# A change to a kernel

A Trainium2 kernel in Tile for eight cores. Each change is traced through the code before it is run; then its result is given, and at the end why.

## The inputs

From the reference program:

~~~python
D_MODEL = 1024
BATCH = 1
SEQ = 512
DEPTH = 1
MLA_HEADS = 8
MLA_NOPE_DIM = 64
MLA_ROPE_DIM = 32
MLA_V_DIM = 64
MLA_Q_RANK = 256
MLA_KV_RANK = 128
MOBA_HEADS = 8
MOBA_HEAD_DIM = 64
MOBA_BLOCK = 256
MOBA_TOPK = 3
MOBA_Q_CHUNK = 32
D_FF = 4 * D_MODEL
ROPE_THETA = 10000.0
NORM_EPS = 1e-6
Q_BLOCK = 128
NEG_INF = -1e30
MLA_WIDTH = MLA_HEADS * MLA_V_DIM
MOBA_WIDTH = MOBA_HEADS * MOBA_HEAD_DIM
MIX_WIDTH = MLA_WIDTH + MOBA_WIDTH
IN_COLS = MLA_Q_RANK + MLA_KV_RANK + MLA_ROPE_DIM + 3 * MOBA_WIDTH
kernel_name = 'hymba_mla_moba_sandwich_layer'
_drawn_inputs = setup_float32
def setup_float32(seed: int = 0) -> dict:
    key = jax.random.key(0)
    ks = jax.random.split(key, 14)
    def nrm(k, shape, scale):
        return jax.random.normal(k, shape, jnp.float32) * scale
    def gain(k, n):
        return 1.0 + 0.05 * jax.random.normal(k, (DEPTH, n), jnp.float32)
    return {
        'x': nrm(ks[0], (BATCH, SEQ, D_MODEL), 1.0),
        'attn_pre_g': gain(ks[1], D_MODEL),
        'w_in': nrm(ks[2], (DEPTH, D_MODEL, IN_COLS), D_MODEL ** -0.5),
        'mla_q_norm_g': gain(ks[3], MLA_Q_RANK),
        'w_mla_q_up': nrm(ks[4], (DEPTH, MLA_Q_RANK, MLA_HEADS * (MLA_NOPE_DIM + MLA_ROPE_DIM)), MLA_Q_RANK ** -0.5),
        'mla_kv_norm_g': gain(ks[5], MLA_KV_RANK),
        'w_mla_kv_up': nrm(ks[6], (DEPTH, MLA_KV_RANK, MLA_HEADS * (MLA_NOPE_DIM + MLA_V_DIM)), MLA_KV_RANK ** -0.5),
        'w_out': nrm(ks[7], (DEPTH, MIX_WIDTH, D_MODEL), MIX_WIDTH ** -0.5),
        'attn_post_g': gain(ks[8], D_MODEL),
        'mlp_pre_g': gain(ks[9], D_MODEL),
        'w_up': nrm(ks[10], (DEPTH, D_MODEL, D_FF), D_MODEL ** -0.5),
        'w_down': nrm(ks[11], (DEPTH, D_FF, D_MODEL), D_FF ** -0.5),
        'mlp_post_g': gain(ks[12], D_MODEL),
    }
def setup_float32(seed=0):
    import zlib
    import numpy as np
    out = dict(_drawn_inputs(seed))
    spreads = {}
    factors = {}
    for name, (base, spread) in spreads.items():
        noise = np.random.default_rng([zlib.crc32(name.encode()), seed]).standard_normal(out[name].shape)
        drawn = base * np.exp(spread * noise) if base else spread * noise
        out[name] = __import__('jax').numpy.asarray(drawn.astype(out[name].dtype))
    for name, factor in factors.items():
        out[name] = (out[name] * factor).astype(out[name].dtype)
    return out
def setup_inputs():
    return {k: jnp.asarray(v).astype(jnp.bfloat16) for k, v in setup_float32(0).items()}
~~~

## The kernel

This version passes the check below. Lines that stand in the diff are not repeated here, as marked.

~~~python
import math
import ml_dtypes
import numpy as np
import concourse.bass as bass
from concourse import mybir
BF = mybir.dt.bfloat16
F32 = mybir.dt.float32
ACT = mybir.ActivationFunctionType
ALU = mybir.AluOpType
AX = mybir.AxisListType
GROUPS = [list(range(8))]
EPS = 1e-6
S, D = 512, 1024
def input_shard_spec():
    eight = ("core_a", "core_b", "hbm")
    return {
        "x": (None, eight, None),
        "w_mla_q_up": (None, None, eight),
        "w_mla_kv_up": (None, None, eight),
        "w_up": (None, None, eight),
        "w_down": (None, eight, None),
    }
def _tables():
    bf = ml_dtypes.bfloat16
    ident = np.eye(128, dtype=np.float32)
    q = np.arange(128)
    mask_n = np.where(q[None, :] <= q[:, None], 0.0, -1e30).astype(np.float32)
    mask_t = mask_n.T.copy()
    rot = np.zeros((128, 128), np.float32)
    for base in (0, 64):
        for i in range(32):
            rot[base + 32 + i, base + i] = -1.0
            rot[base + i, base + 32 + i] = 1.0
    pos = np.arange(S, dtype=np.float32)
    def angles(half):
        inv = (1.0 / (np.float32(10000.0) ** (np.arange(half, dtype=np.float32) / np.float32(half)))).astype(np.float32)
        return pos[:, None] * inv[None, :]
    a64 = angles(32)
    a32 = angles(16)
    p = np.arange(128)
    cosq = np.cos(a64)[:, p % 32].T
    sinq = np.sin(a64)[:, p % 32].T
    tabm = np.concatenate([np.cos(a32)[:, np.arange(32) % 16].T, np.sin(a32)[:, np.arange(32) % 16].T]).astype(bf)
    sel = np.zeros((128, 64), np.float32)
    for k in range(128):
        for h in range(2):
            sel[k, h * 32 + h * 16 + k % 16] = 1.0
    small = np.concatenate([mask_n, mask_t, rot, sel], axis=1).astype(bf)
    rope = np.concatenate([cosq, sinq], axis=1).astype(bf)
    pa = np.arange(128)
    ha, qa, aa = pa // 64, (pa // 16) % 4, pa % 16
# ... lines 52 to 59 stand in the diff
    kr = np.zeros((8, 64, 64), np.float32)
    for r in range(8):
        for t in range(64):
            tok = 64 * r + t
            c, s = np.cos(a32[tok]), np.sin(a32[tok])
            kr[r, t] = np.concatenate([c, c, -s, s])
    return ident.astype(bf), small, rope, tabm, f32, hsel.astype(bf), kr
def kernel(tc, ins, outs):
    nc = tc.nc
    PE, DVE, SC, GP, SP = nc.tensor, nc.vector, nc.scalar, nc.gpsimd, nc.sync
    ET = mybir.EngineType
    out = outs[0][0]
    names = ("ident", "small", "rope", "tabm", "f32", "hsel", "kr")
    ident_d, small_d, rope_d, tabm_d, f32_d, hsel_d, kr_d = (
        nc.inline_tensor(a, name="t_" + n) for n, a in zip(names, _tables())
    )
    def after(inst, earlier):
        tc.add_manual_dep(
            inst.ins,
            earlier.ins.name,
            mybir.DependencyInfo(mybir.DependencyClass.Sync, mybir.DependencyReason.DATA),
            reason="keep the DMA engines free for the exchange",
        )
    with tc.sbuf_pool(name="sb", bufs=1) as sb, tc.psum_pool(name="ps", bufs=8) as ps:
        def T(name, shape, dt=BF):
            return sb.tile(shape, dt, name=name)
        def bank(dt=F32):
            return ps.tile([128, 1024 if dt == BF else 512], dt, name="bank", tag="bank")
        uTo = T("uTo", [128, 8, 64])
        uTg = [T(f"uTg{i}", [128, 8, 4, 64]) for i in range(2)]
        cTo = T("cTo", [128, 4, 64])
        cTg = T("cTg", [128, 8, 4, 64])
# ... lines 92 to 105 stand in the diff
            def exchange(dst, src, **pattern):
                sem = next(sems)
                inc = cc.remote_dma_broadcast_einops(dst, src, remote_sem=sem, **pattern)
                trigger = cc.last_trigger
                cc.wait_inc(sem, inc, acquire=[dst])
# ... lines 111 to 136 stand in the diff
            GP.dma_start(out=g12[10:11, :], in_=ins["mla_kv_norm_g"][0].rearrange("(k p) -> k p", p=128))
            GP.dma_start(out=g12[0:8, :], in_=ins["mlp_pre_g"][0].rearrange("(k p) -> k p", p=128))
            gp2 = T("gp2", [2, 1024])
            GP.dma_start(out=gp2[:, 0:512], in_=ins["attn_post_g"][0].rearrange("(h f) -> h f", h=2))
            GP.dma_start(out=gp2[:, 512:1024], in_=ins["mlp_post_g"][0].rearrange("(h f) -> h f", h=2))
            hsel = T("hsel", [2, 256])
            GP.dma_start(out=hsel[:], in_=hsel_d[:, :])
            epst = T("epst", [128, 1], F32)
            DVE.memset(epst[:], EPS)
            lat = T("lat", [64, 512])
            DVE.memset(lat[:, 384:512], 0.0)
            qT = [T(f"qT{h}", [128, 512]) for h in range(2)]
            kT = [T(f"kT{h}", [128, 512]) for h in range(2)]
            va = [T(f"va{h}", [128, 4, 65]) for h in range(2)]
            dk = [96, 64]
            scale = [96.0**-0.5, 64.0**-0.5]
# ... lines 153 to 179 stand in the diff
                    gT0[:, 4 * i : 4 * i + 4].unsqueeze(2).broadcast_to([128, 4, 64]),
# ... lines 181 to 288 stand in the diff
            lnl = T("lnl", [64, 2], F32)
            SC.activation(lnl[:], ssl[:], ACT.Ln, bias=epst[0:64])
            rl = T("rl", [64, 2], F32)
            SC.activation(rl[:], lnl[:], ACT.Exp, scale=-0.5)
            krr = T("krr", [64, 64], F32)
            DVE.tensor_tensor(krr[:, 0:32], lps[0:64, 384:416], krt[:, 0:32], ALU.mult)
            DVE.tensor_tensor(krr[:, 32:48], lps[0:64, 400:416], krt[:, 32:48], ALU.mult)
# ... lines 296 to 309 stand in the diff
                cTo[:],
                ltp[:, 0:256].rearrange("p (j t) -> p j t", j=4),
                gT1[:, 8:12].unsqueeze(2).broadcast_to([128, 4, 64]),
# ... lines 313 to 318 stand in the diff
                for t in range(2):
# ... lines 320 to 362 stand in the diff
            DVE.tensor_copy(mixT[:].rearrange("p s t -> p (s t)"), xps[:, 0:512])
            sent_m = exchange(mixR[:], mixT[:], rearrange="R p S t -> S p R t")
            wdn = T("wdn", [128, 4, 1024])
            wdn_d = ins["w_down"][0].rearrange("(k p) c -> p k c", p=128)
            for i in range(2):
                d = SP.dma_start(out=wdn[:, 2 * i : 2 * i + 2], in_=wdn_d[:, 2 * i : 2 * i + 2])
                if i == 0:
                    after(d, sent_m)
            gpost = []
            for n in range(2):
                gps = bank()
                PE.matmul(gps[:], hsel[:, 128 * n : 128 * n + 128], gp2[:, 512 * n : 512 * n + 512], start=True, stop=True)
                g = T(f"gpost{n}", [128, 512])
                SC.activation(g[:], gps[:], ACT.Copy)
                gpost.append(g)
            yps = bank()
            for r in range(8):
                for h in range(2):
                    PE.matmul(
                        yps[64 * h : 64 * h + 64, :], mixR[:, r, :], wo[:, r, 512 * h : 512 * h + 512], start=r == 0, stop=r == 7
                    )
            ss1 = T("ss1", [128, 1], F32)
            SC.activation(junk[:, 0:512], yps[:], ACT.Square, accum_out=ss1[:])
            ty = T("ty", [128, 512], F32)
            DVE.tensor_tensor(ty[:], yps[:], gpost[0][:], ALU.mult)
            mps1 = bank()
# ... lines 389 to 451 stand in the diff
                for h in range(2):
                    PE.matmul(
                        fps[lo:hi, :], sel[h], yR[q][:, 512 * h : 512 * h + 512], start=h == 0, stop=h == 1, tile_position=(0, lo)
                    )
                ss = T(f"ssf{q}", [128, 1], F32)
                SC.activation(junk[lo:hi, 0:512], fps[lo:hi, :], ACT.Square, scale=r2b[lo:hi], accum_out=ss[lo:hi])
                t = T(f"tf{q}", [128, 512], F32)
                DVE.scalar_tensor_tensor(t[lo:hi, :], fps[lo:hi, :], r2b[lo:hi], gpost[1][lo:hi, :], ALU.mult, ALU.mult)
                return ss, t
            def finish(q, ss, t):
                lo, hi = 32 * q, 32 * q + 32
                mps = bank()
                PE.matmul(mps[lo:hi, 0:1], pair_b[lo:hi, lo:hi], ss[lo:hi], start=True, stop=True)
                r = rsq(f"f{q}", mps[lo:hi, 0:1], lo, hi)
                DVE.scalar_tensor_tensor(oB[q][lo:hi, :], t[lo:hi, :], r[lo:hi], h1b[lo:hi, :], ALU.mult, ALU.add)
                exchange(oG[q][lo:hi], oB[q][lo:hi, :], repeat="R p f -> S p R f")
# ... lines 468 to 482 stand in the diff
~~~

## The check

Each version is built for the chip and then run in the instruction-level simulator with its race detector on. The run must end, and the outputs must be finite and agree with the reference within bounds. A version can fail by a data race, a semaphore race, a deadlock, NaN or inf, wrong values, a read of memory that it has not written, or a refusal by the build. The simulator fills memory that was never written with NaN and refuses most reads of bytes that still belong to an earlier tile. Tile gives a tile its slot at its first write; tiles of one tag take their slots in the order in which the code first writes them, while other ready work may be reordered; a deadlock over slots is found when the kernel is built.

## Change 1, to the kernel above

~~~diff
--- before.py
+++ after.py
@@ -52,8 +52,8 @@
     qb, hb, ab = pa // 32, (pa // 16) % 2, pa % 16
     pair_a = ((qa[:, None] == qa[None, :]) & (aa[:, None] == aa[None, :])) / 1024.0
     pair_b = ((qb[:, None] == qb[None, :]) & (ab[:, None] == ab[None, :])) / 1024.0
-    perm = (ha[:, None] == hb[None, :]) & (qa[:, None] == qb[None, :]) & (aa[:, None] == ab[None, :])
-    f32 = np.concatenate([pair_a, pair_b, perm], axis=1).astype(np.float32)
+    pair_ab = ((qa[:, None] == qb[None, :]) & (aa[:, None] == ab[None, :])) / 1024.0
+    f32 = np.concatenate([pair_a, pair_b, pair_ab], axis=1).astype(np.float32)
     hsel = np.zeros((2, 256), np.float32)
     hsel[ha, pa] = 1.0
     hsel[hb, 128 + pa] = 1.0
@@ -92,14 +92,14 @@
         mixT = T("mixT", [128, 8, 64])
         mixR = T("mixR", [128, 8, 64])
         u2To = T("u2To", [128, 8, 64])
-        u2Tg = [T(f"u2Tg{i}", [128, 8, 4, 64]) for i in range(2)]
+        u2Tg = [T(f"u2Tg{i}", [128, 8, 2, 64]) for i in range(4)]
         yP = [T(f"yP{i}", [128, 1024]) for i in range(4)]
         yR = [T(f"yR{i}", [128, 1024]) for i in range(4)]
         oB = [T(f"oB{i}", [128, 512]) for i in range(4)]
         oG = [T(f"oG{i}", [128, 8, 512]) for i in range(4)]
-        shared = [uTg[0], uTg[1], cTg, mixR, u2Tg[0], u2Tg[1], *yR, *oG]
+        shared = [uTg[0], uTg[1], cTg, mixR, *u2Tg, *yR, *oG]
         with (
-            tc.collective(replica_groups=GROUPS, shared_outs=[t[:] for t in shared], sems=14) as cc,
+            tc.collective(replica_groups=GROUPS, shared_outs=[t[:] for t in shared], sems=18) as cc,
             tc.manual_schedule(engines={ET.PE, ET.SP}),
         ):
             sems = iter(cc.sems)
@@ -111,26 +111,21 @@
                 return trigger
             xn = T("xn", [64, 1024])
             SP.dma_start(out=xn[:], in_=ins["x"][0])
-            g8 = T("g8", [8, 128])
-            SC.dma_start(out=g8[:], in_=ins["attn_pre_g"][0].rearrange("(k p) -> k p", p=128))
             ident_t = T("ident", [128, 128])
             SC.dma_start(out=ident_t[:], in_=ident_d[:, :])
             ident = ident_t[:]
+            g8 = T("g8", [8, 128])
+            SC.dma_start(out=g8[:], in_=ins["attn_pre_g"][0].rearrange("(k p) -> k p", p=128))
             SC.preload_act_table_set("natural_log_exp_and_others")
-            pid = SP.partition_id()
             w_in = ins["w_in"][0].rearrange("(k p) c -> p k c", p=128)
             wlat = T("wlat", [128, 8, 416])
+            for i in range(2):
+                SP.dma_start(out=wlat[:, 4 * i : 4 * i + 4], in_=w_in[:, 4 * i : 4 * i + 4, 0:416])
+            pid = SP.partition_id()
             wqk = T("wqk", [128, 8, 128])
             wv = T("wv", [128, 8, 64])
             SP.dma_start(out=wqk[:, :, 0:64], in_=w_in[:, :, bass.ds(pid * 64 + 416, 64)])
             SP.dma_start(out=wqk[:, :, 64:128], in_=w_in[:, :, bass.ds(pid * 64 + 928, 64)])
-            small = T("small", [128, 448])
-            SP.dma_start(out=small[:], in_=small_d[:, :])
-            mask_n, mask_t, rotm = (small[:, 128 * i : 128 * i + 128] for i in range(3))
-            sel = [small[:, 384:416], small[:, 416:448]]
-            rope = T("rope", [128, 1024])
-            SP.dma_start(out=rope[:], in_=rope_d[:, :])
-            cosq, sinq = rope[:, 0:512], rope[:, 512:1024]
             g12 = T("g12", [12, 128])
             DVE.memset(g12[:], 1.0)
             GP.dma_start(out=g12[8:10, :], in_=ins["mla_q_norm_g"][0].rearrange("(k p) -> k p", p=128))
@@ -153,27 +148,33 @@
             for h in range(2):
                 DVE.memset(kT[h][dk[h] : dk[h] + 1, :], 1.0)
                 DVE.memset(va[h][:, :, 64:65], 1.0)
-            junk = T("junk", [128, 1024], F32)
-            junk2 = T("junk2", [128, 512], F32)
+            junk = T("junk", [128, 512], F32)
+            junk2 = T("junk2", [64, 512], F32)
             gps0 = bank(BF)
             PE.transpose(gps0[:, 0:8], g8[:], ident[0:8, 0:8])
             gT0 = T("gT0", [128, 8], F32)
             DVE.tensor_copy(gT0[:], gps0[:, 0:8])
-            def rsq(name, ms, lo=0, hi=128, power=-0.5):
+            def rsq(name, ms, lo=0, hi=128, power=-0.5, bias=None):
                 ln = sb.tile([128, 1], F32, name=f"ln_{name}")
-                SC.activation(ln[lo:hi], ms, ACT.Ln, bias=epst[lo:hi])
+                SC.activation(ln[lo:hi], ms, ACT.Ln, bias=epst[lo:hi] if bias is None else bias)
                 r = sb.tile([128, 1], F32, name=f"r_{name}")
                 SC.activation(r[lo:hi], ln[lo:hi], ACT.Exp, scale=power)
                 return r
-            ss0 = T("ss0", [64, 1], F32)
-            SC.activation(junk[0:64, :], xn[:], ACT.Square, scale=1.0 / 32.0, accum_out=ss0[:])
-            r0 = rsq("0", ss0[:], 0, 64)
-            u0 = T("u0", [64, 1024])
+            ss0 = T("ss0", [64, 3], F32)
+            SC.activation(junk[0:64, :], xn[:, 0:512], ACT.Square, scale=1.0 / 32.0, accum_out=ss0[:, 0:1])
+            DVE.scalar_tensor_tensor(
+                junk2[:], xn[:, 512:1024], 1.0 / 1024.0, xn[:, 512:1024], ALU.mult, ALU.mult, accum_out=ss0[:, 1:2]
+            )
+            DVE.tensor_scalar(ss0[:, 2:3], ss0[:, 1:2], EPS, None, ALU.add)
+            r0 = rsq("0", ss0[:, 0:1], 0, 64, bias=ss0[:, 2:3])
+            diag = T("diag", [64, 64])
+            DVE.tensor_scalar(diag[:], ident[0:64, 0:64], r0[0:64], None, ALU.mult)
             for i in range(2):
-                DVE.tensor_scalar(u0[:, 512 * i : 512 * i + 512], xn[:, 512 * i : 512 * i + 512], r0[0:64], None, ALU.mult)
-                tp = bank(BF)
+                tp = bank()
                 for k in range(4):
-                    PE.transpose(tp[:, 64 * k : 64 * k + 64], u0[:, 512 * i + 128 * k : 512 * i + 128 * k + 128], ident[0:64, 0:64])
+                    PE.matmul(
+                        tp[:, 64 * k : 64 * k + 64], xn[:, 512 * i + 128 * k : 512 * i + 128 * k + 128], diag[:], start=True, stop=True
+                    )
                 DVE.tensor_tensor(
                     uTo[:, 4 * i : 4 * i + 4],
                     tp[:, 0:256].rearrange("p (k t) -> p k t", k=4),
@@ -181,108 +182,32 @@
                     ALU.mult,
                 )
                 sent_u = exchange(uTg[i][:], uTo[:, 4 * i : 4 * i + 4], repeat="R p k t -> S p R k t")
-            first = SP.dma_start(out=wv[:], in_=w_in[:, :, bass.ds(pid * 64 + 1440, 64)])
+            krt = T("krt", [64, 64], F32)
+            first = SP.dma_start(out=krt[:], in_=kr_d[bass.ds(pid, 1), :, :])
             after(first, sent_u)
-            for i in range(2):
-                SP.dma_start(out=wlat[:, 4 * i : 4 * i + 4], in_=w_in[:, 4 * i : 4 * i + 4, 0:416])
-            krt = T("krt", [64, 64], F32)
-            SP.dma_start(out=krt[:], in_=kr_d[bass.ds(pid, 1), :, :])
+            SP.dma_start(out=wv[:], in_=w_in[:, :, bass.ds(pid * 64 + 1440, 64)])
+            rope = T("rope", [128, 1024])
+            SP.dma_start(out=rope[:], in_=rope_d[:, :])
+            cosq, sinq = rope[:, 0:512], rope[:, 512:1024]
+            small = T("small", [128, 448])
+            SP.dma_start(out=small[:], in_=small_d[:, :])
+            mask_n, mask_t, rotm = (small[:, 128 * i : 128 * i + 128] for i in range(3))
+            sel = [small[:, 384:416], small[:, 416:448]]
             wqu = T("wqu", [128, 2, 128])
             SP.dma_start(out=wqu[:, :, 0:96], in_=ins["w_mla_q_up"][0].rearrange("(k p) c -> p k c", p=128))
             wkvu = T("wkvu", [128, 128])
             SP.dma_start(out=wkvu[:], in_=ins["w_mla_kv_up"][0])
             tabm = T("tabm", [128, 512])
-            SP.dma_start(out=tabm[64:128, :], in_=tabm_d[:, :])
-            f32c = T("f32c", [128, 384], F32)
-            SP.dma_start(out=f32c[:], in_=f32_d[:, :])
-            pair_a, pair_b, perm = (f32c[:, 128 * i : 128 * i + 128] for i in range(3))
-            xo = T("xo", [128, 512])
-            for h in range(2):
-                SP.dma_start(out=xo[64 * h : 64 * h + 64, :], in_=ins["x"][0][:, 512 * h : 512 * h + 512])
-            qps = bank()
+            SP.dma_start(out=tabm[64:96, :], in_=tabm_d[0:32, :])
+            tabs = T("tabs", [128, 512])
+            SP.dma_start(out=tabs[64:96, :], in_=tabm_d[32:64, :])
+            lps = bank()
             for k in range(8):
-                PE.matmul(qps[:], wqk[:, k, :], uTg[k // 4][:, :, k % 4, :], start=k == 0, stop=k == 7)
-            qraw = T("qraw", [128, 512])
-            SC.activation(qraw[:], qps[:], ACT.Copy)
-            t1 = T("t1", [128, 512])
-            t2 = T("t2", [128, 512])
-            DVE.tensor_tensor(t1[:], qps[:], cosq, ALU.mult)
-            vps = bank()
-            for k in range(8):
-                PE.matmul(vps[0:64, :], wv[:, k, :], uTg[k // 4][:, :, k % 4, :], start=k == 0, stop=k == 7)
-                if k == 2:
-                    rps = bank()
-                    PE.matmul(rps[:], rotm, qraw[:], start=True, stop=True)
-                    DVE.tensor_tensor(t2[:], rps[:], sinq, ALU.mult)
-                    DVE.tensor_tensor(qT[1][0:64, :], t1[0:64, :], t2[0:64, :], ALU.add)
-                    DVE.tensor_tensor(kT[1][0:64, :], t1[64:128, :], t2[64:128, :], ALU.add)
-            def v_tiles(h, src, lo):
-                vT = T(f"vT{h}", [128, 512])
-                SC.activation(vT[lo : lo + 64, :], src, ACT.Copy)
-                def transposes():
-                    vtp = bank(BF)
-                    for q in range(4):
-                        PE.transpose(
-                            vtp[:, 64 * q : 64 * q + 64], vT[lo : lo + 64, 128 * q : 128 * q + 128], ident[lo : lo + 64, lo : lo + 64]
-                        )
-                    DVE.tensor_copy(va[h][:, :, 0:64], vtp[:, 0:256].rearrange("p (q d) -> p q d", q=4))
-                return transposes
-            v1_transposes = v_tiles(1, vps[0:64, :], 0)
-            GP.tensor_scalar(wqu[:, :, 96:112], wqu[:, :, 80:96], -1.0, None, ALU.mult)
-            GP.tensor_copy(wqu[:, :, 112:128], wqu[:, :, 64:80])
-            onat = T("onat", [128, 4, 128])
-            class Head:
-                def __init__(self, h):
-                    self.h, self.K = h, dk[h]
-                    self.nm = T(f"nm{h}", [128, 4])
-                    self.b, self.p = [None] * 4, [None] * 4
-                    self.rec = T(f"rec{h}", [128, 4], F32)
-                    self.ops = None
-                def scores(self, i):
-                    h, K, n = self.h, self.K, 128 * (i + 1)
-                    b = self.b[i] = bank()
-                    PE.matmul(b[:, 0:n], qT[h][0:K, n - 128 : n], kT[h][0:K, 0:n], start=True, stop=False)
-                    PE.matmul(b[:, n - 128 : n], ident, mask_n, start=False, stop=True)
-                    DVE.tensor_reduce(self.nm[:, i : i + 1], b[:, 0:n], AX.X, ALU.max, negate=True)
-                def probs(self, i):
-                    h, K, n, b = self.h, self.K, 128 * (i + 1), self.b[i]
-                    q = slice(n - 128, n)
-                    PE.matmul(b[K : K + 1, 0:128], self.nm[:, i : i + 1], ident, start=True, stop=True)
-                    SC.activation(qT[h][K : K + 1, q], b[K : K + 1, 0:128], ACT.Copy)
-                    for j in range(i + 1):
-                        k = slice(128 * j, 128 * j + 128)
-                        PE.matmul(b[:, k], kT[h][0 : K + 1, k], qT[h][0 : K + 1, q], start=True, stop=j < i)
-                    PE.matmul(b[:, q], ident, mask_t, start=False, stop=True)
-                    p = self.p[i] = T(f"pT{h}{i}", [128, n])
-                    SC.activation(p[:], b[:, 0:n], ACT.Exp, scale=scale[h])
-                def values(self, i):
-                    h = self.h
-                    if self.ops is None:
-                        self.ops = bank()
-                    o = self.ops[:, 65 * i : 65 * i + 65]
-                    for j in range(i + 1):
-                        PE.matmul(o, self.p[i][:, 128 * j : 128 * j + 128], va[h][:, j, :], start=j == 0, stop=j == i)
-                def normalize(self, lo, hi):
-                    h = self.h
-                    ov = self.ops[:, 0:260].rearrange("p (i d) -> p i d", i=4)[:, lo:hi]
-                    DVE.reciprocal(self.rec[:, lo:hi], ov[:, :, 64])
-                    DVE.tensor_tensor(
-                        onat[:, lo:hi, 64 * h : 64 * h + 64],
-                        ov[:, :, 0:64],
-                        self.rec[:, lo:hi].unsqueeze(2).broadcast_to([128, hi - lo, 64]),
-                        ALU.mult,
-                    )
-            moba, mla = Head(1), Head(0)
-            for i in (3, 2, 1, 0):
-                moba.scores(i)
-            v1_transposes()
-            lps = bank()
-            def latents(lo, hi):
-                for k in range(lo, hi):
-                    PE.matmul(lps[0:64, 0:416], uTo[:, k, :], wlat[:, k, :], start=k == 0, stop=k == 7)
-            latents(0, 4)
-            moba.probs(3)
-            latents(4, 8)
+                PE.matmul(lps[0:64, 0:416], uTo[:, k, :], wlat[:, k, :], start=k == 0, stop=k == 7)
+            gps1 = bank(BF)
+            PE.transpose(gps1[:, 0:12], g12[:], ident[0:12, 0:12])
+            gT1 = T("gT1", [128, 12], F32)
+            DVE.tensor_copy(gT1[:], gps1[:, 0:12])
             ssl = T("ssl", [64, 2], F32)
             SC.activation(junk[0:64, 0:256], lps[0:64, 0:256], ACT.Square, scale=1.0 / 16.0, accum_out=ssl[:, 0:1])
             SC.activation(junk[0:64, 0:128], lps[0:64, 256:384], ACT.Square, scale=128.0**-0.5, accum_out=ssl[:, 1:2])
@@ -296,14 +221,13 @@
             DVE.tensor_tensor(krr[:, 48:64], lps[0:64, 384:400], krt[:, 48:64], ALU.mult)
             DVE.tensor_tensor(lat[:, 448:480], krr[:, 0:32], krr[:, 32:64], ALU.add)
             DVE.tensor_scalar(lat[:, 0:256], lps[0:64, 0:256], rl[:, 0:1], None, ALU.mult)
-            DVE.tensor_scalar(lat[:, 256:384], lps[0:64, 256:384], rl[:, 1:2], None, ALU.mult)
-            moba.probs(2)
-            moba.values(3)
+            SC.activation(lat[:, 256:384], lps[0:64, 256:384], ACT.Copy, scale=rl[:, 1:2])
+            qps = bank()
+            def project_qk(lo, hi):
+                for k in range(lo, hi):
+                    PE.matmul(qps[:], wqk[:, k, :], uTg[k // 4][:, :, k % 4, :], start=k == 0, stop=k == 7)
+            project_qk(0, 6)
             ltp = bank(BF)
-            gps1 = bank(BF)
-            PE.transpose(gps1[:, 0:12], g12[:], ident[0:12, 0:12])
-            gT1 = T("gT1", [128, 12], F32)
-            DVE.tensor_copy(gT1[:], gps1[:, 0:12])
             for j in range(4):
                 PE.transpose(ltp[:, 64 * j : 64 * j + 64], lat[:, 128 * j : 128 * j + 128], ident[0:64, 0:64])
             DVE.tensor_tensor(
@@ -313,6 +237,12 @@
                 ALU.mult,
             )
             sent_c = exchange(cTg[:], cTo[:], repeat="R p k t -> S p R k t")
+            project_qk(6, 8)
+            qraw = T("qraw", [128, 512])
+            SC.activation(qraw[:], qps[:], ACT.Copy)
+            t1 = T("t1", [128, 512])
+            t2 = T("t2", [128, 512])
+            DVE.tensor_tensor(t1[:], qps[:], cosq, ALU.mult)
             wo = T("wo", [128, 8, 1024])
             wo_d = ins["w_out"][0].rearrange("(t r p) d -> t p r d", t=2, p=64)
             for i in range(2):
@@ -320,43 +250,149 @@
                     d = SP.dma_start(out=wo[64 * t : 64 * t + 64, 4 * i : 4 * i + 4], in_=wo_d[t, :, 4 * i : 4 * i + 4])
                     if i == t == 0:
                         after(d, sent_c)
+            f32c = T("f32c", [128, 384], F32)
+            SP.dma_start(out=f32c[:], in_=f32_d[:, :])
+            pair_a, pair_b, pair_ab = (f32c[:, 128 * i : 128 * i + 128] for i in range(3))
+            xo = T("xo", [128, 512])
+            for h in range(2):
+                SP.dma_start(out=xo[64 * h : 64 * h + 64, :], in_=ins["x"][0][:, 512 * h : 512 * h + 512])
             wup = T("wup", [128, 8, 512])
             wup_d = ins["w_up"][0].rearrange("(k p) c -> p k c", p=128)
             for i in range(2):
                 SP.dma_start(out=wup[:, 4 * i : 4 * i + 4], in_=wup_d[:, 4 * i : 4 * i + 4])
-            moba.probs(1)
-            moba.values(2)
-            moba.probs(0)
-            moba.values(1)
-            moba.values(0)
-            moba.normalize(0, 4)
+            vps = bank()
+            for k in range(8):
+                for e in range(2):
+                    PE.matmul(
+                        vps[64 * e : 64 * e + 64, 0:256],
+                        wv[:, k, :],
+                        uTg[k // 4][:, 4 * e : 4 * e + 4, k % 4, :],
+                        start=k == 0,
+                        stop=k == 7,
+                    )
+                if k == 4:
+                    rps = bank()
+                    PE.matmul(rps[:], rotm, qraw[:], start=True, stop=True)
+                    DVE.tensor_tensor(t2[:], rps[:], sinq, ALU.mult)
+                    DVE.tensor_tensor(qT[1][0:64, :], t1[0:64, :], t2[0:64, :], ALU.add)
+                    DVE.tensor_tensor(kT[1][0:64, :], t1[64:128, :], t2[64:128, :], ALU.add)
+            vT = T("vT", [128, 256])
+            SC.activation(vT[:], vps[:, 0:256], ACT.Copy)
+            GP.tensor_scalar(wqu[:, :, 96:112], wqu[:, :, 80:96], -1.0, None, ALU.mult)
+            GP.tensor_copy(wqu[:, :, 112:128], wqu[:, :, 64:80])
             mq = bank()
             for k in range(2):
                 PE.matmul(mq[:], wqu[:, k, :], cTg[:, :, k, :], start=k == 0, stop=k == 1)
             mk = bank()
-            PE.matmul(mk[:], wkvu[:], cTg[:, :, 2, :], start=True, stop=True)
+            PE.matmul(mk[0:64, :], wkvu[:, 0:64], cTg[:, :, 2, :], start=True, stop=True)
+            mv = bank()
+            for r in range(8):
+                lo = 64 * (r % 2)
+                PE.matmul(
+                    mv[lo : lo + 64, 64 * (r // 2) : 64 * (r // 2) + 64], cTg[:, r, 2, :], wkvu[:, 64:128], start=True, stop=True
+                )
             m1 = T("m1", [128, 512])
             m2 = T("m2", [128, 512])
+            GP.tensor_copy(kT[0][64:96, :].rearrange("p (r t) -> p r t", r=8), cTg[64:96, :, 3, :])
+            SC.activation(m2[64:96, :], mq[96:128, :], ACT.Copy)
             DVE.tensor_tensor(m1[64:96, :], mq[64:96, :], tabm[64:96, :], ALU.mult)
-            DVE.tensor_tensor(m2[64:96, :], mq[96:128, :], tabm[96:128, :], ALU.mult)
             SC.activation(qT[0][0:64, :], mq[0:64, :], ACT.Copy)
             SC.activation(kT[0][0:64, :], mk[0:64, :], ACT.Copy)
-            GP.tensor_copy(kT[0][64:96, :].rearrange("p (r t) -> p r t", r=8), cTg[64:96, :, 3, :])
+            DVE.tensor_tensor(m2[64:96, :], m2[64:96, :], tabs[64:96, :], ALU.mult)
             DVE.tensor_tensor(qT[0][64:96, :], m1[64:96, :], m2[64:96, :], ALU.add)
-            v0_transposes = v_tiles(0, mk[64:128, :], 64)
-            for i in (3, 2, 1, 0):
-                mla.scores(i)
-            v0_transposes()
-            mla.probs(3)
-            mla.probs(2)
-            mla.values(3)
-            mla.probs(1)
-            mla.values(2)
-            mla.normalize(2, 4)
-            mla.probs(0)
-            mla.values(1)
-            mla.values(0)
-            mla.normalize(0, 2)
+            DVE.tensor_copy(va[0][:, :, 0:64], mv[:, 0:256].rearrange("p (q d) -> p q d", q=4))
+            vtp = bank(BF)
+            for c in range(2):
+                PE.transpose(vtp[:, 128 * c : 128 * c + 128], vT[:, 128 * c : 128 * c + 128], ident)
+            DVE.tensor_copy(
+                va[1][:, :, 0:64].rearrange("p (e c) d -> p c e d", e=2),
+                vtp[:, 0:256].rearrange("p (c e d) -> p c e d", c=2, e=2),
+            )
+            onat = T("onat", [128, 4, 128])
+            class Head:
+                def __init__(self, h):
+                    self.h, self.K = h, dk[h]
+                    self.nm = T(f"nm{h}", [128, 4])
+                    self.rec = T(f"rec{h}", [128, 4], F32)
+                    self.o = None
+                    self.nat, self.p = {}, {}
+                def scores(self, tiles):
+                    h, K = self.h, self.K
+                    slots = {3: (0, 0), 2: (1, 0), 0: (1, 384), 1: (2, 0)}
+                    banks = {}
+                    for i in tiles:
+                        b, off = slots[i]
+                        if b not in banks:
+                            banks[b] = bank()
+                        n = 128 * (i + 1)
+                        s_ = banks[b][:, off : off + n]
+                        PE.matmul(s_, qT[h][0:K, n - 128 : n], kT[h][0:K, 0:n], start=True, stop=False)
+                        PE.matmul(s_[:, n - 128 : n], ident, mask_n, start=False, stop=True)
+                        DVE.tensor_reduce(self.nm[:, i : i + 1], s_, AX.X, ALU.max, negate=True)
+                def maxima(self, lo, hi):
+                    h, K = self.h, self.K
+                    b = bank()
+                    for i in range(lo, hi):
+                        PE.matmul(b[K : K + 1, 128 * i : 128 * i + 128], self.nm[:, i : i + 1], ident, start=True, stop=True)
+                    SC.activation(qT[h][K : K + 1, 128 * lo : 128 * hi], b[K : K + 1, 128 * lo : 128 * hi], ACT.Copy)
+                def probs(self, lo, hi):
+                    h, K = self.h, self.K
+                    groups = [[0, 1, 2, 3]] if lo == 3 else [[0, 2], [1]]
+                    for js in groups:
+                        b, off = bank(), 0
+                        for j in js:
+                            first = max(lo, j)
+                            n = 128 * (hi - first)
+                            PE.matmul(
+                                b[:, off : off + n],
+                                kT[h][0 : K + 1, 128 * j : 128 * j + 128],
+                                qT[h][0 : K + 1, 128 * first : 128 * hi],
+                                start=True,
+                                stop=j != first,
+                            )
+                            if j == first:
+                                PE.matmul(b[:, off : off + 128], ident, mask_t, start=False, stop=True)
+                            off += n
+                        p = T(f"p{h}{lo}{js[0]}", [128, off])
+                        SC.activation(p[:], b[:, 0:off], ACT.Exp, scale=scale[h])
+                        off = 0
+                        for j in js:
+                            first = max(lo, j)
+                            for i in range(first, hi):
+                                self.p[i, j] = p[:, off + 128 * (i - first) : off + 128 * (i - first) + 128]
+                            off += 128 * (hi - first)
+                def values(self, lo, hi):
+                    h = self.h
+                    b = bank()
+                    for i in range(lo, hi):
+                        o = b[:, 65 * i : 65 * i + 65]
+                        for j in range(i + 1):
+                            PE.matmul(o, self.p[i, j], va[h][:, j, :], start=j == 0, stop=j == i)
+                    ov = b[:, 0:260].rearrange("p (i d) -> p i d", i=4)[:, lo:hi]
+                    DVE.reciprocal(self.rec[:, lo:hi], ov[:, :, 64])
+                    DVE.tensor_tensor(
+                        onat[:, lo:hi, 64 * h : 64 * h + 64],
+                        ov[:, :, 0:64],
+                        self.rec[:, lo:hi].unsqueeze(2).broadcast_to([128, hi - lo, 64]),
+                        ALU.mult,
+                    )
+            moba, mla = Head(1), Head(0)
+            moba.scores((3,))
+            moba.scores((2, 1, 0))
+            moba.maxima(3, 4)
+            mla.scores((3,))
+            moba.probs(3, 4)
+            moba.maxima(0, 3)
+            mla.scores((2, 1, 0))
+            moba.probs(0, 3)
+            moba.values(3, 4)
+            mla.maxima(3, 4)
+            mla.probs(3, 4)
+            mla.maxima(0, 3)
+            moba.values(0, 3)
+            mla.probs(0, 3)
+            mla.values(3, 4)
+            mla.values(0, 3)
             xps = bank(BF)
             for i in (3, 2, 1, 0):
                 PE.transpose(xps[:, 128 * i : 128 * i + 128], onat[:, i, :], ident)
@@ -389,63 +425,67 @@
             PE.matmul(mps1[:, 0:1], pair_a, ss1[:], start=True, stop=True)
             r1 = rsq("1", mps1[:, 0:1])
             h1c = T("h1c", [128, 512])
-            for j in range(2):
-                c = slice(256 * j, 256 * j + 256)
+            h1 = T("h1", [128, 512], F32)
+            for j in range(4):
+                c = slice(128 * j, 128 * j + 128)
                 DVE.scalar_tensor_tensor(h1c[:, c], ty[:, c], r1[:], xo[:, c], ALU.mult, ALU.add)
-            h1 = T("h1", [128, 512], F32)
-            for i in range(2):
                 tp = bank(BF)
-                for j in (2 * i, 2 * i + 1):
-                    PE.transpose(tp[:, 128 * j : 128 * j + 128], h1c[:, 128 * j : 128 * j + 128], ident)
+                PE.transpose(tp[:, 0:128], h1c[:, c], ident)
                 DVE.tensor_tensor(
-                    u2To[:, 4 * i : 4 * i + 4].rearrange("p (j h) t -> p j h t", h=2),
-                    tp[:, 256 * i : 256 * i + 256].rearrange("p (j h t) -> p j h t", j=2, h=2),
-                    gT1[:, 0:8].rearrange("p (h j) -> p j h", h=2)[:, 2 * i : 2 * i + 2].unsqueeze(3).broadcast_to([128, 2, 2, 64]),
+                    u2To[:, 2 * j : 2 * j + 2],
+                    tp[:, 0:128].rearrange("p (h t) -> p h t", h=2),
+                    gT1[:, 0:8].rearrange("p (h j) -> p j h", h=2)[:, j].unsqueeze(2).broadcast_to([128, 2, 64]),
                     ALU.mult,
                 )
-                exchange(u2Tg[i][:], u2To[:, 4 * i : 4 * i + 4], repeat="R p k t -> S p R k t")
+                exchange(u2Tg[j][:], u2To[:, 2 * j : 2 * j + 2], repeat="R p k t -> S p R k t")
             DVE.scalar_tensor_tensor(h1[:], ty[:], r1[:], xo[:], ALU.mult, ALU.add)
+            h1b = T("h1b", [128, 512], F32)
+            for q in range(4):
+                for h in range(2):
+                    SP.dma_start(
+                        out=h1b[32 * q + 16 * h : 32 * q + 16 * h + 16, :], in_=h1[64 * h + 16 * q : 64 * h + 16 * q + 16, :]
+                    )
             ss2 = T("ss2", [128, 1], F32)
             SC.activation(junk[:, 0:512], h1[:], ACT.Square, accum_out=ss2[:])
+            ups = [bank() for _ in range(4)]
+            def up(j, f):
+                for h in range(2):
+                    PE.matmul(
+                        ups[f][:],
+                        wup[:, 4 * h + j, 128 * f : 128 * f + 128],
+                        u2Tg[j][:, :, h, :].rearrange("p r (q a) -> p q r a", q=4),
+                        start=j == h == 0,
+                        stop=j == 3 and h == 1,
+                    )
+            for j in range(2):
+                for f in range(4):
+                    up(j, f)
             mps2 = bank()
-            PE.matmul(mps2[:, 0:1], pair_a, ss2[:], start=True, stop=True)
-            r2a = rsq("2", mps2[:, 0:1], power=-1.0)
-            hps = bank()
-            PE.matmul(hps[:], perm, h1[:], start=True, stop=True)
-            h1b = T("h1b", [128, 512], F32)
-            SC.activation(h1b[:], hps[:], ACT.Copy)
-            r2ps = bank()
-            PE.matmul(r2ps[:, 0:1], perm, r2a[:], start=True, stop=True)
-            r2b = T("r2b", [128, 1], F32)
-            SC.activation(r2b[:], r2ps[:, 0:1], ACT.Copy)
-            ups = [bank() for _ in range(4)]
-            for i in range(2):
-                for f in range(4):
-                    for kp in range(4):
-                        PE.matmul(
-                            ups[f][:],
-                            wup[:, (kp % 2) * 4 + 2 * i + kp // 2, 128 * f : 128 * f + 128],
-                            u2Tg[i][:, :, kp, :].rearrange("p r (q a) -> p q r a", q=4),
-                            start=i == kp == 0,
-                            stop=i == 1 and kp == 3,
-                        )
+            PE.matmul(mps2[:, 0:1], pair_ab, ss2[:], start=True, stop=True)
+            r2b = rsq("2", mps2[:, 0:1], power=-1.0)
+            for f in range(4):
+                for j in range(2, 4):
+                    up(j, f)
             aT = T("aT", [128, 4, 512])
             for f in range(4):
                 rl_ = T(f"relu{f}", [128, 512], F32)
                 SC.activation(rl_[:], ups[f][:], ACT.Relu)
                 DVE.scalar_tensor_tensor(aT[:, f, :], ups[f][:], 0.0, rl_[:], ALU.max, ALU.mult)
-            def down(q):
-                for h in range(2):
-                    dps = bank()
-                    for f in range(4):
-                        PE.matmul(
-                            dps[:], aT[:, f, 128 * q : 128 * q + 128], wdn[:, f, 512 * h : 512 * h + 512], start=f == 0, stop=f == 3
-                        )
-                    if h == 0:
-                        SC.activation(yP[q][:, 0:512], dps[:], ACT.Copy)
-                    else:
-                        DVE.tensor_copy(yP[q][:, 512:1024], dps[:])
-                exchange(yR[q][:], yP[q][:], rearrange="R (S a) f -> S (R a) f")
+            def down(q, h):
+                dps = bank()
+                for f in range(4):
+                    PE.matmul(
+                        dps[:], aT[:, f, 128 * q : 128 * q + 128], wdn[:, f, 512 * h : 512 * h + 512], start=f == 0, stop=f == 3
+                    )
+                c = slice(512 * h, 512 * h + 512)
+                if h == 0:
+                    SC.activation(yP[q][:, c], dps[:], ACT.Copy)
+                else:
+                    DVE.tensor_copy(yP[q][:, c], dps[:])
+                if q == 3:
+                    exchange(yR[q][:, c], yP[q][:, c], rearrange="R (S a) f -> S (R a) f")
+                elif h == 1:
+                    exchange(yR[q][:], yP[q][:], rearrange="R (S a) f -> S (R a) f")
             def reduce(q):
                 lo, hi = 32 * q, 32 * q + 32
                 fps = bank()
@@ -468,15 +508,15 @@
                 ov = out.rearrange("(r q a) (h f) -> q h a r f", r=8, q=4, h=2)[q]
                 for h in range(2):
                     (SP, SC)[h].dma_start(out=ov[h], in_=oG[q][lo + 16 * h : lo + 16 * h + 16])
-            down(0)
-            down(1)
-            down(2)
-            st0 = reduce(0)
-            down(3)
-            finish(0, *st0)
-            st1 = reduce(1)
-            finish(1, *st1)
-            st2 = reduce(2)
-            finish(2, *st2)
-            st3 = reduce(3)
-            finish(3, *st3)
+            st = {}
+            for q in range(4):
+                for h in range(2):
+                    down(q, h)
+                    if q >= 2:
+                        if h == 0:
+                            st[q - 2] = reduce(q - 2)
+                        else:
+                            finish(q - 2, *st[q - 2])
+            for q in (2, 3):
+                st[q] = reduce(q)
+                finish(q, *st[q])
~~~

### Trace

1. The hunks, in order.
 - `_tables`: `perm` becomes `pair_ab`.
 - `u2Tg` goes from 2 tiles `[128, 8, 4, 64]` to 4 tiles `[128, 8, 2, 64]`; `sems` goes from 14 to 18.
 - The load order on SP and SC changes; `krt` now carries the `sent_u` dependency.
 - `junk`/`junk2` shrink; the x norm is split over SC and DVE; `u0` and its transposes become matmuls with `diag`.
 - Latents move first, `project_qk` is split, and V is projected in two column halves.
 - MLA V is computed token-major (`mv`), and rope uses `tabs`.
 - `Head` is rewritten with shared banks.
 - `h1c`/`u2` exchange goes in 4 chunks, `h1b` comes by DMA, `r2b` comes directly from `pair_ab`, and `down(q, h)` sends q=3 in halves.

2. Semaphores. `next(sems)` runs for u (2), c (1), mix (1), u2 (4), y (q=0,1,2 once each, q=3 twice, so 5) and o (4): 17 in all. The old count was 2+1+1+2+4+4 = 14, exactly its constant. With 18 the iterator does not run out. One semaphore has no increment and no wait, so no wait can be met wrongly by it.

3. Norm. SC sums x²/1024 over columns 0:512 into `ss0[:, 0:1]`, and DVE sums the other half into column 1. Column 2 is column 1 plus EPS and serves as the Ln bias, giving ln(a+b+eps) over 64 partitions. `junk` use is at most 512 columns everywhere printed, including `junk[lo:hi, 0:512]`. `junk2[:]` is `[64,512]`, matching `xn[:, 512:1024]`. Both inputs start in quadrant 0, and the accumulator is fp32.

4. `diag[s,t] = ident·r0[s]`. The matmul with lhsT `xn[:, 128 cols]` of shape [64,128] and rhs [64,64] gives x[t,p]·r0[t], shape [128,64]. Columns are 64k for k=0..3. Each group is a single `start=True` matmul, so later bit clears lose no data. Rounding r0 to bf16 is comparable to the old rounding of `u0`.

5. SP order: could an ordered load wait on something that itself needs a later load? SP issues wlat, wqk, then krt (after `sent_u`), wv, rope, small, wqu, wkvu, tabm, tabs, then wo (after `sent_c`). `sent_u` needs xn, ident and g8. `sent_c` needs wlat, krt and g12 (GP). All are issued before their gates. The wdn gate `sent_m` needs small, rope, wqu, wkvu and tabs, also earlier. The `h1b` copies follow wdn and need f32c and xo, which precede wdn. No cycle.

6. Latents. `lat` columns 0:256, 256:384 and 448:480 are written, and the memset covers the rest. `ACT.Copy` with `scale=rl[:, 1:2]` is a [64,1] pointer scale. The Trainium skill's page on ScalarE activation tables says scale and bias may be per-partition SBUF pointers whichever table is read. gT1 is now written before its use in `cTo`.

7. `project_qk(0, 6)` starts at k=0, and (6, 8) stops at k=7. The transposes between them use `ltp`, another bank, so qps's written bits are untouched.

8. V for head 1. `vps[64e:64e+64, 0:256]` for e=0,1 interleaves two open groups in one bank. Do the two k=0 `start=True` matmuls clear each other? As the Trainium skill's PSUM page has it, the clear covers bank × written quadrants: quadrants 0–1 against 2–3. They are independent. `vT[64e+d, n]` is token 256e+n. Transpose c gives `vtp[t, 128c+64e+d]`, which is token 256e+128c+t, q=2e+c. The `(e c)` split of `va[1]` agrees.

9. `mv`: r=0 goes to partitions 0:64, cols 0:64; r=5 to partitions 64:128, cols 128:192; r=7 to 64:128, cols 192:256. Token 64r+t = 128(r//2)+64(r%2)+t, so q=r//2 is right. Each is a one-matmul group.

10. Rope. `tabm_d` has 64 rows: cos 0:32 to `tabm[64:96]`, sin 32:64 to `tabs[64:96]`. `m2[64:96]` is first written by SC from `mq[96:128]`, then multiplied in place by an operand in the same quadrant. The sum lands in `qT[0][64:96]`. Every byte read has a writer.

11. Scores banks. i=3 uses 512 columns of bank 0. i=2 uses 0:384 and i=0 uses 384:512 of bank 1. i=1 uses 0:256 of bank 2. PE's write of i=0 meets DVE's reduction of i=2 in one bank. Tile orders same-bank pairs of two engines in a tensor, so there is no collision. The i=2 group was already closed, so the clear does no harm.

12. `probs(3,4)`: js 0..3, n=128 each, the mask on j=3 only, 512 columns. `probs(0,3)`: j=0 n=384 at 0, j=2 n=128 at 384, total 512; j=1 n=256. The mask goes to the first 128 columns, which are i=j. It follows its own start matmul directly, before the next start clears the bits. For `self.p`: (2,1) is p{h}01 columns 128:256; (2,2) is columns 384:512 of p{h}00. The names p130, p100, p101, p030, p000 and p001 are distinct.

13. `maxima(0, 3)` writes row K, columns 0:384, from nm columns 0..2, whose reductions are emitted earlier. `probs` reads row K after it. `values(3,4)` reads only columns 195:260, which it wrote; `values(0,3)` reads 0:195 of its own bank. All four `onat` tiles and both heads are filled before xps.

14. Slots. The longest-held banks are the four `ups`. Beside them come one-shot banks such as mps2 and dps, whose readers need no later PE work. In attention, each bank's readers depend only on earlier PE instructions. In-order PE with 8 slots always frees one.

15. u2. `u2To[:, 2j+h]` carries features 512h+128j, with gain index 4h+j from the `(h j)` view. `up` pairs `wup[:, 4h+j]` with `u2Tg[j][:, :, h, :]`, 512 columns. Start is at j=h=0 and stop at j=3, h=1, one bank per f.

16. `h1b`: `h1` row 64h+16q+a goes to 32q+16h+a, the former permutation. `pair_ab` sums both h rows with equal (q,a) and yields the result in layout b. Power −1 matches the squared relu.

17. Down. For q=3, halves 0:512 and 512:1024 of `yR[3]` arrive on separate semaphores, each acquiring its own slice. `reduce(3)` reads half h in matmul h, and the two acquires cover both reads. `reduce(0)` runs after both halves of q=0 were sent. `finish(q-2)` uses a stored state. All cores issue the same order, so no core waits on a peer's later step.

18. Weighing: no hunk yields a fault. The riskiest new accesses are the shared score bank, closed by Tile's same-bank serialisation, and the split `yR[3]`, closed by `acquire=[dst]` on each half. What remains uncertain is builder treatment of the unused 18th semaphore and of the DVE `accum_out` form. The forecast is that the version passes.

Verdict before the run: it passes the check (chance of passing: 82 in 100).

### Result

The version passed the check.

## Why change 1 passed

A near version failed with a data race:

~~~text
concourse.bass_interp.WorkerRaceCondition: Worker process crashed during simulation: 1 (exit code 1), 2 (exit code 1), 4 (exit code 1), 5 (exit code 1), 8 (exit code 1)
[cut]
~~~

From that version to this one:

~~~diff
--- before.py
+++ after.py
@@ -303,12 +303,10 @@
             DVE.tensor_copy(va[0][:, :, 0:64], mv[:, 0:256].rearrange("p (q d) -> p q d", q=4))
             vtp = bank(BF)
-            for q in range(4):
-                e, c = q // 2, q % 2
-                PE.transpose(
-                    vtp[:, 64 * q : 64 * q + 64],
-                    vT[64 * e : 64 * e + 64, 128 * c : 128 * c + 128],
-                    ident[64 * e : 64 * e + 64, 64 * e : 64 * e + 64],
-                )
-            DVE.tensor_copy(va[1][:, :, 0:64], vtp[:, 0:256].rearrange("p (q d) -> p q d", q=4))
+            for c in range(2):
+                PE.transpose(vtp[:, 128 * c : 128 * c + 128], vT[:, 128 * c : 128 * c + 128], ident)
+            DVE.tensor_copy(
+                va[1][:, :, 0:64].rearrange("p (e c) d -> p c e d", e=2),
+                vtp[:, 0:256].rearrange("p (c e d) -> p c e d", c=2, e=2),
+            )
             onat = T("onat", [128, 4, 128])
             class Head:
~~~

The risk sat in the V transposes for head 1. `vT` holds tokens 0–255 on partitions 0–63 and tokens 256–511 on partitions 64–127. The near version transposed each half separately, from `vT[64 * e : 64 * e + 64, ...]`, into the one bank `vtp`. With e=0 the operands start at array row 0, and with e=1 at row 64. Each output covers all 128 partitions, so two row tiles wrote the same bank and quadrants. The Trainium skill's PSUM page says that different row tiles may not access one bank at the same time and that software must order them. Between two TensorE instructions Tile gives only queue order, which does not cover that case.

The message reports a race but its text is cut, so the pair is likely q=1 and q=2, where e changes. The differing lines touch little else.

The passing line `PE.transpose(vtp[:, 128 * c : 128 * c + 128], vT[:, 128 * c : 128 * c + 128], ident)` uses all 128 rows both times, so there is only one row tile. The `(e c)` and `(c e d)` views then put the blocks at q=2e+c. The kernel before the change was safe differently: each `v_tiles` call kept one `lo` for all four transposes into its bank. On a chip, the page's measured matmul case gives error 1004 or wrong sums; these transposes were not run there.

The trace in hindsight. The forecast was right, but no step closed the risk that the near version exposes. Step 8 came closest: it checked the clearing between the partition halves of `vps` and the token order of `vtp`, and both recount correctly, with q=2e+c. It never asked which array rows the transposes into `vtp` use. Step 18 named the shared score bank and `yR[3]` as riskiest instead. The pass settles for the checker the two doubts of step 18, the unused 18th semaphore (17 sends) and the DVE `accum_out` form. Step 14 argued in general terms that a slot always frees; the build found no deadlock.

To carry over. When a change stacks data on partitions 0–63 and 64–127 and then transposes or multiplies it, check the start partition of the TensorE inputs for every write into one PSUM bank: two row tiles of one tiling mode on the same quadrants need separate banks, one full-height instruction, or a wait or an explicit drain between them.
